# A change to a kernel

A Trainium2 kernel in raw Bass. Each change is traced through the code before it is run; then its result is given, and at the end why.

## The inputs

From the reference program:

~~~python
D_MODEL = 1024
BATCH = 1
SEQ = 512
DEPTH = 1
HEAD_DIM = 64
SB_HEADS = 8
SB_WIDTH = SB_HEADS * HEAD_DIM
RW_HEADS = 8
RW_WIDTH = RW_HEADS * HEAD_DIM
DECAY_LORA = 64
ICLR_LORA = 64
GATE_LORA = 160
N_BRANCHES = 2
SHIFT_WIDTH = 3 * RW_WIDTH + DECAY_LORA + ICLR_LORA + GATE_LORA
IN_COLS = 3 * SB_WIDTH + SHIFT_WIDTH + N_BRANCHES * D_MODEL
N_GROUPS = 4
EXPERTS_PER_GROUP = 8
N_EXPERTS = N_GROUPS * EXPERTS_PER_GROUP
TOP_K_IN_GROUP = 2
D_EXPERT = 512
Q_BLOCK = 128
NORM_EPS = 1e-6
GN_EPS = 64e-5
L2_EPS = 1e-12
kernel_name = 'hybrid_stickbreak_rwkv7_hmoe_block'
_drawn_inputs = setup_inputs
def setup_inputs(seed: int = 0) -> dict:
    key = jax.random.key(seed)
    ks = jax.random.split(key, 32)
    f32 = jnp.float32
    L = DEPTH
    def nrm(k, shape, scale):
        return jax.random.normal(k, shape, f32) * scale
    return {
        'x': nrm(ks[0], (BATCH, SEQ, D_MODEL), 1.0),
        'c': nrm(ks[1], (BATCH, D_MODEL), 1.0),
        'w_mod': nrm(ks[2], (L, D_MODEL, 6 * D_MODEL), 0.5 * D_MODEL ** -0.5),
        'b_mod': nrm(ks[3], (L, 6 * D_MODEL), 0.01),
        'norm_gains': 1.0 + nrm(ks[4], (L, 4, D_MODEL), 0.02),
        'w_in': nrm(ks[5], (L, D_MODEL, IN_COLS), D_MODEL ** -0.5),
        'gate_bias': nrm(ks[6], (L, N_BRANCHES * D_MODEL), 0.01),
        'shift_mu': jax.random.uniform(ks[7], (L, SHIFT_WIDTH), f32),
        'w0': nrm(ks[8], (L, RW_WIDTH), 0.5),
        'w_decay_up': nrm(ks[9], (L, DECAY_LORA, RW_WIDTH), 0.5 * DECAY_LORA ** -0.5),
        'a0': nrm(ks[10], (L, RW_WIDTH), 0.1),
        'w_iclr_up': nrm(ks[11], (L, ICLR_LORA, RW_WIDTH), ICLR_LORA ** -0.5),
        'w_gate_up': nrm(ks[12], (L, GATE_LORA, RW_WIDTH), GATE_LORA ** -0.5),
        'k_k': 0.85 + nrm(ks[13], (L, RW_WIDTH), 0.05),
        'k_a': 1.0 + nrm(ks[14], (L, RW_WIDTH), 0.05),
        'r_k': nrm(ks[15], (L, RW_HEADS, HEAD_DIM), 0.1),
        'lnx_w': 1.0 + nrm(ks[16], (L, RW_WIDTH), 0.02),
        'lnx_b': nrm(ks[17], (L, RW_WIDTH), 0.01),
        'w_o_sb': nrm(ks[18], (L, SB_WIDTH, D_MODEL), SB_WIDTH ** -0.5),
        'w_o_rw': nrm(ks[19], (L, RW_WIDTH, D_MODEL), RW_WIDTH ** -0.5),
        'w_out': nrm(ks[20], (L, D_MODEL, D_MODEL), D_MODEL ** -0.5),
        'w_group': nrm(ks[21], (L, D_MODEL, N_GROUPS), D_MODEL ** -0.5),
        'w_router': nrm(ks[22], (L, D_MODEL, N_EXPERTS), D_MODEL ** -0.5),
        'w_up1': nrm(ks[23], (L, N_EXPERTS, D_MODEL, D_EXPERT), D_MODEL ** -0.5),
        'w_up3': nrm(ks[24], (L, N_EXPERTS, D_MODEL, D_EXPERT), D_MODEL ** -0.5),
        'w_down': nrm(ks[25], (L, N_EXPERTS, D_EXPERT, D_MODEL), D_EXPERT ** -0.5),
    }
def setup_inputs(seed=0):
    import zlib
    import numpy as np
    out = dict(_drawn_inputs(seed))
    spreads = {}
    factors = {'gate_bias': 7.372, 'k_k': 4.407, 'lnx_w': 3.122, 'lnx_b': 8.0}
    for name, (base, spread) in spreads.items():
        noise = np.random.default_rng([zlib.crc32(name.encode()), seed]).standard_normal(out[name].shape)
        drawn = base * np.exp(spread * noise) if base else spread * noise
        out[name] = __import__('jax').numpy.asarray(drawn.astype(out[name].dtype))
    for name, factor in factors.items():
        out[name] = (out[name] * factor).astype(out[name].dtype)
    return out
~~~

## The kernel

This version passes the check below. Parts that the changes do not touch are left out, as marked.

~~~python
from contextlib import ExitStack
import numpy as np
import concourse.bass as bass
from concourse import mybir
F32 = mybir.dt.float32
F32R = mybir.dt.float32r
I32 = mybir.dt.int32
ALU = mybir.AluOpType
ACT = mybir.ActivationFunctionType
AX = mybir.AxisListType.X
P = 128
T = 512
D = 1024
KD = D // P
NT = T // P
# ... lines 16 to 21 left out
E = 32
EG = 8
NG = 4
CAP = 64
NSET = 3
LOOPED = 30
MAXO = 18
LAST = LOOPED + MAXO
MAXB = LAST + E - LOOPED
# ... lines 31 to 91 left out
def build(nc, x, c, w_mod, b_mod, gains, w_in, gate_bias, shift_mu, w0, w_decay_up, a0, w_iclr_up, w_gate_up,
# ... lines 93 to 95 left out
    with ctx:
# ... lines 97 to 105 left out
        with (nc.sbuf_tensor("results", [P, D], F32R) as yo, nc.sbuf_tensor("key_rows", [P, 2, T], F32) as key_rows,
              nc.sbuf_tensor("key_diagonals", [P, 2, NT, P], F32) as key_diag):
            pass
        with nc.sbuf_tensor("h2_tiles", [P, 2, D], F32) as h2tok:
            pass
        h_lo_first = sb("h_lower_first", [P, 6, T], F32R)
        with (nc.sbuf_tensor("w_upper", [P, 3, KD, P], F32R) as w_hi, nc.sbuf_tensor("h_lower_last", [P, 2, T], F32R) as h_lo_last,
              nc.sbuf_tensor("w_lower1", [P, 4096], F32R) as w_lo1, nc.sbuf_tensor("w_lower2", [P, 4096], F32R) as w_lo2,
              nc.sbuf_tensor("between0", [P, 6 * 2048], F32), nc.sbuf_tensor("wo1_lower", [P, KD, T], F32R) as wo1_lower,
              nc.sbuf_tensor("between1", [P, 7 * 2048], F32), nc.sbuf_tensor("h_upper", [P, KD, T], F32R) as h_hi):
            pass
        with nc.sbuf_tensor("m_lower", [P, KD, T], F32R) as m_lower:
            pass
        with (nc.sbuf_tensor("over0", [P, 4096], F32), nc.sbuf_tensor("wo0_lower", [P, KD, 512], F32R) as wo0_lower,
              nc.sbuf_tensor("over1", [P, 4096 + 1024], F32), nc.sbuf_tensor("m_upper0", [P, 2, 512], F32R) as m_upper0,
              nc.sbuf_tensor("beside_rows", [P, 2048], F32), nc.sbuf_tensor("m_upper2", [P, 4, 512], F32R) as m_upper2,
              nc.sbuf_tensor("over2", [P, 6 * 2048], F32), nc.sbuf_tensor("wo0_upper0", [P, 4, 512], F32R) as wo0_upper0,
              nc.sbuf_tensor("over3", [P, 2048], F32), nc.sbuf_tensor("wo0_upper1", [P, 4, 512], F32R) as wo0_upper1,
              nc.sbuf_tensor("over4", [P, 2048], F32), nc.sbuf_tensor("m_upper1", [P, 2, 512], F32R) as m_upper1,
              nc.sbuf_tensor("over5", [P, 3072], F32), nc.sbuf_tensor("wo1_upper", [P, KD, 512], F32R) as wo1_upper):
            pass
        with (nc.sbuf_tensor("on0", [P, 3 * 4096 + 2048], F32), nc.sbuf_tensor("orw_upper0", [P, 2, D], F32R) as orw_upper0,
              nc.sbuf_tensor("on1", [P, 6 * 2048], F32), nc.sbuf_tensor("orw_upper1", [P, 2, D], F32R) as orw_upper1,
              nc.sbuf_tensor("on2", [P, 2048], F32), nc.sbuf_tensor("y_lower", [P, FT, T], F32R) as y_lo,
              nc.sbuf_tensor("on3", [P, 3 * 2048], F32), nc.sbuf_tensor("orw_lower1", [P, 2, D], F32R) as orw_lower1):
            pass
        ring = sb("ring", [P, 3, 4096])
        with nc.sbuf_tensor("under_gates", [P, 2 * 2048], F32), nc.sbuf_tensor("gate_upper", [P, 2, KD, P], F32R) as gate_hi:
            pass
        with nc.sbuf_tensor("below", [P, 10 * 2048], F32), nc.sbuf_tensor("sp_parts", [P, 4, ZW], F32R) as sp_parts:
            pass
        with nc.sbuf_tensor("under_back", [P, 12 * 2048 + 512], F32), nc.sbuf_tensor("back", [P, NSET, T], F32R) as back:
# ... lines 138 to 142 left out
        with nc.sbuf_tensor("h_lower_kept", [P, 2, T], F32R) as h_kept:
# ... lines 144 to 149 left out
        SAs = sb("SAs", [P, 2, FT * HD])
        rt = sb("rt", [P, 2048 // 4])
# ... lines 152 to 154 left out
        nblk_i = sb("nblk_i", [1, 24], I32)
        ps = ctx.enter_context(nc.psum_tensor("ps", [P, 8, 512], F32))
        psf = ps[:, :, :].rearrange("p b n -> p (b n)")
        def K(name):
            a, w = CONST[name]
            return cst[:, a:a + w]
        def V(name, i=None, n=1):
            a, w = PAR[name]
            return par[:, a:a + w] if i is None else par[:, a + i:a + i + n]
        def S(i, n=1):
            return arena[:, i:i + n, :].rearrange("p a b -> p (a b)")
# ... lines 166 to 180 left out
        AR = S(s_AR, 2).rearrange("p (f c a t) -> p f c a t", f=FT, c=NCH, a=2)
# ... lines 182 to 190 left out
        rows = S(s_rows, 2).rearrange("p (m n) -> p m n", m=4)
# ... lines 192 to 217 left out
        hrow = [S(14, 1)[:, 512 * u:512 * u + 512] for u in range(NSET)]
        hgT = S(12, 1)[:, 0:512].rearrange("p (k s) -> p k s", k=KD)
# ... lines 220 to 223 left out
        key, w_slot, w_now, std2 = route2[:, 0:2 * NT], route2[:, 8:8 + MAXB], route2[:, 64:64 + NSET], route2[:, 72:72 + NT]
# ... lines 225 to 237 left out
            return ps[:, FIN_BANK[t]:FIN_BANK[t] + 2, :]
        def up_pair(u, k):
            if u == 0:
                return ring[:, 0:2, 512 * k:512 * k + 512]
            q, o = k // 4, 512 * (k % 4)
            first, step = ((8, 2), (0, 15))[u - 1]
            return arena[:, first + q:first + q + step + 1:step, o:o + 512]
# ... lines 245 to 251 stand in the diff
        silp_ready, mod_done, wr_in = sem("silp_ready"), sem("mod_done"), sem("wr_in")
        prow_zero, rows_in, rows_turned = sem("prow_zero"), sem("rows_in"), sem("rows_turned")
        consts_in, params_in, lora_in, x_in = sem("consts_in"), sem("params_in"), sem("lora_in"), sem("x_in")
        ring_in = [sem(f"place{i}_in") for i in range(7)]
        dve_chunk = sem("dve_chunk")
        act_link, dve_link = sem("act_link"), sem("dve_link")
        acc_ready, modcol_done, modcol_ready = sem("acc_ready"), sem("modcol_done"), sem("modcol_ready")
# ... lines 259 to 289 left out
        modc_turned, rows_moved = sem("modc_turned"), sem("rows_moved")
        register_pass = sem("register_pass")
        y_done, rstd1, x1_ready, rstd2, x1T_done, x1T_evac = (sem(n) for n in (
            "y_done", "rstd1", "x1_ready", "rstd2", "x1T_done", "x1T_evac"))
        half_squared = sem("half_squared")
        h2_moved, table_ready = sem("h2_moved"), sem("table_ready")
        logit_done, gsum_ready, oh_ready, rank_done, factor_ready, table_done, route_ready = (sem(n) for n in (
# ... lines 297 to 299 left out
        zeroed, idx_link = sem("zeroed"), sem("idx_link")
        w_now_ready, back_step = sem("w_now_ready"), sem("back_step")
        back_done, back_added, yo_upper, x1_back = (sem(n) for n in (
            "back_done", "back_added", "yo_upper", "x1_back"))
        hg_done, hg_ready, up_done, sil_ready, hid_ready, ht_done, ht_ready, down_done, yo_ready = (sem(n) for n in (
# ... lines 305 to 307 left out
        BACK_BANK, FIN_BANK = (4, 6, 4, 6), (4, 6, 0, 2)
# ... lines 309 to 340 left out
        before = {}
# ... lines 342 to 367 left out
        def ring_place(n):
            if slot_of[n] >= 5:
                return S({5: 6, 6: 11}[slot_of[n]], 2)
            at = {3: 4096, 4: 4096 + 2048}.get(slot_of[n], 4096 * slot_of[n])
# ... lines 372 to 420 left out
        def _(sp):
            sp.wait_ge(params_in, 16 * N_SMALL)
            for n, (name, src, width, sl) in enumerate(chunk_table):
# ... lines 424 to 440 left out
                if name == "WO0":
                    sp.wait_ge(sb_gated, KD)
                    sp.wait_ge(rows_moved, 16)
                    for m in range(4):
                        if m in (0, 3):
                            sp.dma_start(rows[:, 0, :] if m == 0 else row_out, mod_dram[m, :].partition_broadcast(P)).then_inc(rows_moved, 16)
                        else:
                            sp.dma_start(V(("SH1", "A1")[m - 1]), mod_dram[m, :].rearrange("(p k) -> p k", k=KD)).then_inc(rows_moved, 16)
# ... lines 449 to 463 left out
            load_first(1, 1)
            sp.wait_ge(y_done, 2 * NT)
            load_expert(sp, 0, 0, 0)
            load_expert(sp, 0, 1, 0)
            load_expert(sp, 1, 1, 1)
            sp.wait_ge(x1_ready, 2 * NT)
# ... lines 470 to 476 stand in the diff
                    sp.wait_ge(up_half, NSET * it + (u + 1))
                    load_expert(sp, u, 0, NSET * it + (NSET + u))
                    sp.wait_ge(up_done, NSET * it + (u + 1))
                    load_expert(sp, u, 1, NSET * it + (NSET + u))
                    sp.wait_ge(down_done, NSET * it + (u + 1))
                    load_expert(sp, u, 2, NSET * it + (NSET + u))
            sp.wait_ge(route_ready, 1)
            n_over = sp.value_load(nblk_i[0:1, 1:2], min_val=0, max_val=MAXO // NSET)
            with sp.If(n_over > 0):
                with sp.Fori(0, n_over) as it:
                    for u in range(NSET):
                        e = sp.value_load(nblk_i[0:1, bass.ds(NSET * it + 2 + u, 1)], min_val=0, max_val=E - 1)
                        sp.wait_ge(up_half, NSET * it + (LOOPED + u + 1 - NSET))
                        load_expert(sp, u, 0, e)
                        sp.wait_ge(up_done, NSET * it + (LOOPED + u + 1 - NSET))
                        load_expert(sp, u, 1, e)
                        sp.wait_ge(down_done, NSET * it + (LOOPED + u + 1 - NSET))
# ... lines 494 to 497 left out
            again = sp.value_load(nblk_i[0:1, 20:21], min_val=LOOPED // NSET - 1, max_val=(LOOPED + MAXO) // NSET - 1)
            for u in range(E - LOOPED):
                sp.wait_ge(up_half, NSET * again + (u + 1))
                sp.sem_inc(register_pass, 1)
                load_expert(sp, u, 0, LOOPED + u)
                sp.wait_ge(up_done, NSET * again + (u + 1))
                sp.sem_inc(register_pass, 1)
                load_expert(sp, u, 1, LOOPED + u)
                sp.wait_ge(down_done, NSET * again + (u + 1))
                sp.sem_inc(register_pass, 1)
                load_expert(sp, u, 2, LOOPED + u)
            sp.wait_ge(up_done, NSET * again + NSET)
            sp.sem_inc(register_pass, 1)
            for t in range(NT):
                sp.dma_start(x1_stored[t], h2_dram[P * t:P * t + P, :]).then_inc(h2_moved, 16)
# ... lines 513 to 520 left out
        def _(pool):
# ... lines 522 to 562 left out
                nc.gpsimd.tensor_tensor(orw_lo[k], whole_k, orw_hi[k].bitcast(F32), ALU.subtract).then_inc(w_split, 1)
            def output_weight_lower(half, k):
                pool.wait_ge(w_rounded, W_ROUNDED + KD * half + k + 1)
                nc.gpsimd.tensor_tensor(wo_lo[half][k], chunk(("WO1", "WO0")[half], KD)[:, k, :], wo_hi[half][k].bitcast(F32), ALU.subtract).then_inc(w_split, 1)
            for k in range(KD):
                output_weight_lower(0, k)
            for k in range(KD):
# ... lines 570 to 577 stand in the diff
                    out=hrow[u], out_offset=None, in_=h2_dram.rearrange("t (j n) -> (t j) n", j=2),
# ... lines 579 to 592 stand in the diff
                    nc.gpsimd.tensor_copy(idx_now[:, u:u + 1], idx_i[:, bass.ds(NSET * it + (NSET + u), 1)]).then_inc(idx_link, 1)
                    pool.wait_ge(idx_link, NSET * it + (u + 1))
                    pool.sem_inc(register_pass, 1)
                    gather_rows(u, idx_now[:, u:u + 1])
                    pool.wait_ge(yo_ready, NSET * it + (u + 1))
                    nc.gpsimd.tensor_copy(w_now[:, u:u + 1], w_slot[:, bass.ds(NSET * it + (NSET + u), 1)]).then_inc(w_now_ready, 1)
            for u in range(E - LOOPED):
                pool.wait_ge(hg_done, NSET * again + (u + 1))
                pool.sem_inc(register_pass, 1)
                gather_rows(u, idx_i[:, LAST + u:LAST + u + 1])
            pool.wait_ge(h2_moved, 2 * 16 * NT)
# ... lines 604 to 610 left out
        def _(act):
            links = [0]
            def link(ins):
                links[0] += 1
                ins.then_inc(act_link, 1)
                act.wait_ge(act_link, links[0])
# ... lines 617 to 643 left out
            A(V("rs", 8, 4), V("ss", 0, 4), ACT.Exp, scale=-0.5).then_inc(rstd0, 1)
            act.wait_ge(mod_done, 1)
            def weight_upper(n):
# ... lines 647 to 650 left out
                A(upper(n), chunk(name, KD)[:, ks, cols], ACT.Copy).then_inc(w_rounded, 1)
            weight_upper(0)
            weight_upper(1)
            for k in range(KD):
# ... lines 655 to 657 left out
                if k % 2 == 0:
                    act.wait_ge(xT_done, k + 1)
                    A(h_first[:, k, :], ps[:, X_BANK[k], :], ACT.Identity, scale=V("A1", k), bias=V("SH1", k)).then_inc(xT_even, 1)
# ... lines 661 to 663 left out
                A(h_hi[:, k, :], h_first[:, k, :], ACT.Copy).then_inc(h_rounded, 1)
# ... lines 665 to 780 left out
            for n in range(5 * FT):
                w_out_of_psum(n)
                if n % FT == FT - 1:
                    output_evac(n // FT + 3)
                    if n // FT < 3:
                        at = slice(2 * (n // FT), 2 * (n // FT) + 2)
# ... lines 787 to 800 left out
            for b in range(4):
                act.wait_ge(hp_done, 2 * (b // 2) + 2)
                for f0 in range(2):
                    first = 4 * (b // 2) + (b + f0) % 2
# ... lines 805 to 815 left out
            def gate_evac(n):
                act.wait_ge(mix_done, 2 * KD + n + 1)
                A(gates_rw[:, n, :], ps[:, 2 + n % 2, :], ACT.Sigmoid, bias=V("gb", KD + n)).then_inc(gr_evac, 1)
            for cc in range(NCH):
# ... lines 820 to 822 left out
                A(SAs[:, cc % 2, :].rearrange("p (g b v) -> p g b v", b=2, v=HD),
                  ps[:, 4:6, 256:384].rearrange("p b (g v) -> p g b v", v=HD), ACT.Copy).then_inc(sa_evac, 1)
                act.wait_ge(yc_done, cc + 1)
                for a in (0, HD):
                    A(S4(s_y)[a:a + HD, :, C * cc:C * cc + C],
                      ps[HD - a:2 * HD - a, 7 if cc % 2 else 0, 0:256].rearrange("p (f t) -> p f t", f=FT),
                      ACT.Copy).then_inc(yc_evac, 1)
# ... lines 830 to 839 left out
            for f in range(FT):
# ... lines 841 to 843 left out
                A(norm, norm, ACT.Exp, scale=-0.5).then_inc(gn_rstd, 1)
            for f in range(FT):
                act.wait_ge(yrw_ready, f + 1)
                A(y_hi[f], S4(s_y)[:, f, :], ACT.Copy).then_inc(h_rounded, 1)
# ... lines 848 to 850 left out
            def output_weight_upper(half, k):
                A(wo_hi[half][k], chunk(("WO1", "WO0")[half], KD)[:, k, :], ACT.Copy).then_inc(w_rounded, 1)
            arrived(act, "WO1")
            for k in range(KD):
                output_weight_upper(0, k)
                act.wait_ge(merged_ready, k + 1)
                A(m_hi[k], merged[:, k, :], ACT.Copy).then_inc(h_rounded, 1)
# ... lines 858 to 862 left out
            for t in range(NT):
                act.wait_ge(y_done, t + 1)
                link(A(squares[:, 0:512], ps[:, t, :], ACT.Square, accum_out=V("ss", t)))
                A(V("ss", t), V("ss", t), ACT.Identity, scale=1.0 / D, bias=eps_rms).then_inc(half_squared, 1)
            for t in range(NT):
# ... lines 868 to 871 left out
                A(V("rs", 4 + t), V("ss", 4 + t), ACT.Exp, scale=-0.5).then_inc(rstd1, 1)
                act.wait_ge(x1_ready, 2 * t + 2)
                if t == NT - 1:
                    act.wait_ge(x1T_done, NT + 1)
                    A(x1T[:, t % 2, 0:4, :], ps[:, 2, :].rearrange("p (k t) -> p k t", k=4), ACT.Copy).then_inc(x1T_evac, 1)
                link(A(squares, x1[:, t, :], ACT.Square, accum_out=V("ss", 8 + t)))
                link(A(V("ss", 8 + t), V("ss", 8 + t), ACT.Ln, scale=1.0 / D, bias=eps_rms))
                A(V("rs", 8 + t), V("ss", 8 + t), ACT.Exp, scale=-0.5).then_inc(rstd2, 1)
                if t < NT - 1:
                    act.wait_ge(x1T_done, t + 1)
                    A(x1T[:, t % 2, :, :], psf[:, 1024 * (t % 2):1024 * (t % 2) + D].rearrange("p (k t) -> p k t", k=KD),
                      ACT.Copy).then_inc(x1T_evac, 1)
                act.wait_ge(rstd2, t + 1)
                if t >= 2:
                    act.wait_ge(h2_moved, 16 * t)
                link(A(halves_of(h2tok[:, t % 2, :]), by_halves(x1[:, t, :]), ACT.Copy, scale=V("rs", 8 + t)))
                act.dma_start(h2_dram[P * t:P * t + P, :], h2tok[:, t % 2, :]).then_inc(h2_moved, 16)
            act.wait_ge(oh_ready, 2)
            A(rt[:, 16:32], rt[:, 0:16], ACT.Exp)
# ... lines 891 to 900 stand in the diff
                if final:
                    nc.scalar.preload_act_table_set("natural_log_exp_and_others")
                if loaded is not None:
                    act.wait_ge(w_now_ready, loaded)
                act.wait_ge(down_done, blocks)
                for a, h in ((0, 0), (HD, 512)):
                    last = A(yo[a:a + HD, h:h + 512], ps[a:a + HD, DOWN_BANK, :], ACT.Copy, scale=weight[a:a + HD, :])
                    if final or a:
                        last.then_inc(yo_upper, 1)
# ... lines 910 to 915 stand in the diff
            expert_act(NSET * again + (NSET + 1), w_slot[:, LAST:LAST + 1])
            expert_act(NSET * again + (NSET + 2), w_slot[:, LAST + 1:LAST + 2], final=True)
            act.wait_ge(h2_moved, 2 * 16 * NT)
            for t in range(NT):
                if t < 2:
                    A(row_order(x1_rows[t]), in_row_order(x1_stored[t]), ACT.Copy, scale=std2[:, t:t + 1]).then_inc(x1_ready, 1)
# ... lines 922 to 926 left out
                A(V("rs", 12 + t), V("ss", 12 + t), ACT.Exp, scale=-0.5).then_inc(fin_rstd, 1)
        @block.vector
        def _(dve):
            links = [0]
            def link(ins):
                links[0] += 1
                ins.then_inc(dve_link, 1)
                dve.wait_ge(dve_link, links[0])
            TT, TS, STT, CP = (nc.vector.tensor_tensor, nc.vector.tensor_scalar, nc.vector.scalar_tensor_tensor,
# ... lines 936 to 943 left out
            def mod_rows_out(j):
                dve.wait_ge(mod_done, j + 1)
                row, half = EARLY[j] // 2, EARLY[j] % 2
                CP(acc_e[:, row, 512 * half:512 * half + 512], ps[:, 5 + j % 2, :]).then_inc(acc_ready, 1)
# ... lines 948 to 967 left out
            for t in range(NT):
                TS(xn[:, t, :], xin[:, t, :], V("rs", 8 + t), None, ALU.mult).then_inc(xn_ready, 1)
# ... lines 970 to 972 left out
            CP(par[:, PAR["bmod"][0]:PAR["bmod"][0] + 3 * KD], ps[:, 7, 2 * P:2 * P + 3 * KD]).then_inc(par_ready, 1)
            mod_rows_out(1)
            dve.wait_ge(par_ready, 1)
            def modulation_columns(half):
                at = 4 * half
# ... lines 978 to 980 left out
                STT(V("A1", at, 4), V("A1", at, 4), 1.0, V("g0", at, 4), ALU.add, ALU.mult).then_inc(modcol_ready, 1)
            def odd_rows(half):
                dve.wait_ge(modcol_ready, half + 1)
                for k in (4 * half + 1, 4 * half + 3):
                    dve.wait_ge(xT_done, k + 1)
                    TS(h_first[:, k, :], ps[:, X_BANK[k], :], V("A1", k), V("SH1", k), ALU.mult, ALU.add).then_inc(xT_odd, 1)
# ... lines 987 to 1022 left out
                    ins = nc.vector.tensor_tensor_scan(S4(s_cum)[:, f, sl], K("ones")[:, 0:C], S4(s_sig)[:, f, sl], 0.0,
                                                       ALU.mult, ALU.add)
# ... lines 1025 to 1188 left out
            dve.wait_ge(rows_moved, 80)
# ... lines 1190 to 1197 left out
            io = K("iota64").rearrange("p (o n) -> p o n", o=1)
            o1 = lambda a: a.rearrange("p (t o) -> p t o", o=1)
            R = rview
            ohg, tmg = R(144, 16, 4), R(160, 16, 4)
            gmax, i_g, m1, m2, i1, i2 = (o1(rt[:, a:a + 4]) for a in (40, 44, 48, 52, 56, 60))
            ml, tme, oh1, oh2, oh = (R(a, 128, 4) for a in (176, 304, 432, 560, 688))
# ... lines 1204 to 1206 left out
            def choose(t0):
# ... lines 1208 to 1228 left out
                TT(of(oh), of(oh1), of(oh2), ALU.add).then_inc(oh_ready, 1)
            for t in range(NT):
# ... lines 1231 to 1239 left out
                STT(x1[:, t, 512:1024], y_late[:, t, :], V("rs", 4 + t), x1[:, t, 512:1024], ALU.mult, ALU.add).then_inc(x1_ready, 1)
                STT(x1[:, t, 0:512], y, V("rs", 4 + t), x1[:, t, 0:512], ALU.mult, ALU.add).then_inc(x1_ready, 1)
            dve.wait_ge(x1T_done, NT)
            CP(x1T[:, (NT - 1) % 2, 4:KD, :], ps[:, 3, :].rearrange("p (k t) -> p k t", k=4)).then_inc(x1T_evac, 1)
            dve.wait_ge(rstd2, NT)
            logits_out(2)
            link(logits_out(3))
            choose(2)
            turn = rt[:, 248:248 + 2 * NT]
            place = rt[:, 200 + 2 * NT * 5:200 + 2 * NT * 6]
            i12 = rt[:, 56:64]
            STT(turn.rearrange("p (c t) -> p c t", c=2), i_g.rearrange("p t o -> p o t").broadcast_to((P, 2, NT)), -float(EG),
# ... lines 1252 to 1259 stand in the diff
                    K("m64")[:, 1:8].rearrange("p (m o) -> p m o", o=1).broadcast_to((P, 7, E)), ALU.is_gt))
            link(nc.vector.tensor_reduce(nov.rearrange("p (e o) -> p e o", o=1), cmp7.rearrange("p m e -> p e m"), AX, ALU.add))
            link(nc.vector.tensor_tensor_scan(ends, K("ones")[:, 0:E], nov, float(LOOPED), ALU.mult, ALU.add))
            link(TT(base, ends, nov, ALU.subtract))
            N2 = 2 * NT
            oh12, tm12 = R(432, 256, N2), R(1680, 256, N2)
            rk_, bs_, q_, blk_, rr = (rt[:, 200 + N2 * a:200 + N2 * a + N2] for a in range(5))
            by_choice = lambda a: a.rearrange("p (c t) e -> p c (t e)", c=2)
# ... lines 1268 to 1274 stand in the diff
                    K("m64")[:, 1:8].rearrange("p (o m) -> p o m", o=1).broadcast_to((P, N2, 7)), ALU.is_ge))
            link(nc.vector.tensor_reduce(o1(q_), c7, AX, ALU.add))
            link(STT(blk_, bs_, -1.0, q_, ALU.add, ALU.add))
            link(TT(blk_, blk_, place, ALU.subtract))
            link(STT(blk_, q_, 0.0, blk_, ALU.is_gt, ALU.mult))
            TT(blk_, blk_, place, ALU.add)
            link(STT(rk_, turn, 2.0, rk_, ALU.mult, ALU.add))
            link(STT(rr, q_, -float(CAP), rk_, ALU.mult, ALU.add))
# ... lines 1283 to 1293 stand in the diff
            link(STT(key, blk_, float(CAP), rr, ALU.mult, ALU.add))
            for c in range(2):
                TT(key_diag[:, c], ident3.broadcast_to((P, NT, P)), o1(key[:, NT * c:NT * c + NT]).broadcast_to((P, NT, P)),
                   ALU.mult).then_inc(factor_ready, 1)
            def rows_turned_in(count):
                dve.wait_ge(hg_done, count)
                for k in range(KD):
# ... lines 1301 to 1325 stand in the diff
            link(STT(rt[:, 68:72], rt[:, 36:40], 1.0, rt[:, 64:68], ALU.add, ALU.mult))
# ... lines 1327 to 1334 stand in the diff
            def yo_lower(blocks, weight, final=False):
                dve.wait_ge(yo_upper, blocks)
                for a, h in ((0, 0), (HD, 512)):
                    o = HD - a
                    if final and a:
                        last.then_inc(yo_ready, 1)
                        dve.wait_ge(yo_upper, blocks + 1)
# ... lines 1342 to 1345 left out
            def back_rows(u, turn):
                b, slot = back[:, u, :], slot_key[:, u:u + 1]
                if u == 0:
                    dve.wait_ge(back_step, turn_steps * turn + 1)
                TS(b, key_rows[:, 0, :], slot, None, ALU.is_equal).then_inc(back_step, 1)
                dve.wait_ge(back_step, turn_steps * turn + (2 * u + 2))
                STT(b, key_rows[:, 1, :], slot, b.bitcast(F32), ALU.is_equal, ALU.add).then_inc(back_step, 1)
                if u == NSET - 1:
                    dve.wait_ge(back_step, turn_steps * turn + turn_steps)
                    TS(slot_key, slot_key, float(NSET * CAP), None, ALU.add).then_inc(back_step, 1)
            def expert_dve(before, rows, weight, first=False, last=False):
# ... lines 1357 to 1368 stand in the diff
                if not last:
                    rows_turned_in(before + 2)
                if not first:
# ... lines 1372 to 1388 stand in the diff
            def back_rows_last(u):
                b, slot = back[:, u, :], K("slot")[:, NSET + u:NSET + u + 1]
                link(TS(b, key_rows[:, 0, :], slot, None, ALU.is_equal))
                STT(b, key_rows[:, 1, :], slot, b.bitcast(F32), ALU.is_equal, ALU.add)
            for u in range(E - LOOPED):
                expert_dve(NSET * again + (NSET + u), lambda: back_rows_last(u), w_slot[:, LAST + u:LAST + u + 1],
# ... lines 1395 to 1419 left out
        def _(pe):
# ... lines 1421 to 1524 left out
            for n in range(len(proj_tiles), N_UNITS):
                pe.wait_ge(w_split, n + 1)
                for kk in range(2):
                    k = 2 * (n - len(proj_tiles)) + kk
                    hi, lo = upper(n)[:, kk, :], lower(n)[:, kk, :]
                    for t in range(NT):
                        at, b = slice(P * t, P * t + P), banks[t]
# ... lines 1532 to 1725 left out
            for cc in range(NCH):
                at = 256 * (cc % 4 // 2)
# ... lines 1728 to 1736 left out
            for cc in range(NCH):
# ... lines 1738 to 1764 left out
                for f in range(FT):
                    for step in range(3):
                        for a in (0, HD):
                            if step < 2 and cc < NCH - 1:
                                turn, rows_, cols = (tok[s_Bt], sa, slice(HD * f, HD * f + HD)) if step == 0 else (
# ... lines 1770 to 1774 left out
                            if step > 0 or cc:
                                turn, moved = ((cur[:, HD * f:HD * f + HD], AR[:, f, cc, 1, :]),
# ... lines 1777 to 1782 left out
            for f in range(FT):
                mm(ps[:, GN_BANK[f], :], K("blk"), S4(s_y)[:, f, :], start=True, stop=True).then_inc(gn_sum, 1)
            pe.wait_ge(st_evac, NCH - 1)
            pe.wait_ge(zc_evac, NCH)
            for f in range(FT):
                pe.wait_ge(gn_sq, f + 1)
                pe.wait_ge(yrw_mean, f + 1)
                mm(ps[:, GN_BANK[4 + f], :], K("blk"), S4(s_y2)[:, f, :], start=True, stop=True).then_inc(gn_sqsum, 1)
# ... lines 1791 to 1793 left out
            for f in range(KD):
# ... lines 1795 to 1798 left out
                for k in range(FT):
# ... lines 1800 to 1802 left out
                    at = slice(P * f, P * f + P)
# ... lines 1804 to 1807 left out
            def transposes_x1(t):
                if t:
                    pe.wait_ge(x1T_evac, t)
                for half in (1, 0):
# ... lines 1812 to 1814 left out
                    if t == NT - 1 or half == 0:
                        last.then_inc(x1T_done, 1)
# ... lines 1817 to 1822 left out
            def output_products(half, t, k):
# ... lines 1824 to 1826 left out
                at, bank = slice(P * t, P * t + P), 4 * half + t
# ... lines 1828 to 1843 left out
            def idle_products(count):
                for _ in range(count):
                    mm(ps[:, 1, :], K("ones"), cst[:, 0:512], start=True, stop=True, skip_group_check=True)
# ... lines 1847 to 1851 left out
            oh = rview(688, 128, 4)
            def ranks(t0):
                pe.wait_ge(oh_ready, t0 // 2 + 1)
                mm(ps[:, 4, E * t0:E * (t0 + 2)], K("before"), oh[:, t0:t0 + 2, :], start=(t0 == 0), stop=False, skip_group_check=True)
                for q in (t0, t0 + 1):
                    last = mm(ps[:, 4, E * (q + 1):E * (NT + 1)].rearrange("p (t e) -> p t e", e=E), K("ones"),
                              oh[:, q:q + 1, :].broadcast_to((P, NT - q, E)), start=False, stop=(q == NT - 1), skip_group_check=True)
# ... lines 1859 to 1880 stand in the diff
                turned(u)
            def turned(u):
                hv = hrow[u].rearrange("p (q k) -> p k q", k=KD // 2)
                for k in range(KD // 2):
                    last = tr(ps[:, 0, P * k:P * k + P], hv[:, k, :], ident)
                last.then_inc(hg_done, 1)
            def send_back(u, t, bank):
                for h in range(2):
# ... lines 1889 to 1897 stand in the diff
                            pe.wait_ge(yo_ready, before)
                            pe.wait_ge(back_added, NT * before - 3)
                            for t in range(2):
                                send_back((u - 1) % NSET, t, BACK_BANK[t]).then_inc(back_done, 1)
                        pe.wait_ge(w_in_sem[u][1], it * 32 + 32)
                    for hf in range(2):
                        last = mm(ps[64 * hf:64 * hf + 64, UP_BANK, :].rearrange("p (m n) -> p m n", m=2), hgT[:, k, :],
                                  up_pair(u, k)[:, :, 256 * hf:256 * hf + 256], start=(k == 0), stop=(k == KD - 1))
                last.then_inc(up_done, 1)
            def expert_down(u, it, before):
                pe.wait_ge(hid_ready, NSET * it + (u + 1))
# ... lines 1909 to 1911 left out
                if before is not None:
                    pe.wait_ge(back_added, NT * before - 1)
                    for t in (2, 3):
                        send_back((u - 1) % NSET, t, BACK_BANK[t]).then_inc(back_done, 1)
                pe.wait_ge(ht_ready, NSET * it + (u + 1))
                pe.wait_ge(w_in_sem[u][2], it * down_in(u) + down_in(u))
                hv2 = hidT.rearrange("p (j h s) -> p j h s", j=2, h=2)
                for k in range(4):
                    wd = eset_down[u][k // 2].rearrange("p (k n) -> p k n", k=2)
                    for hf in range(2):
                        last = mm(ps[64 * hf:64 * hf + 64, DOWN_BANK, :], hv2[:, k % 2, k // 2, :],
                                  wd[:, k % 2, 512 * hf:512 * hf + 512], start=(k == 0), stop=(k == 3))
                last.then_inc(down_done, 1)
            def slot_weights():
                for c in range(2):
                    ohr = rview(1168 + 256 * c, 256, 4)
                    for t in range(NT):
                        pe.wait_ge(factor_ready, 2 * NT + 3 + NT * c + t + 1)
                        for hf in range(2):
# ... lines 1931 to 1949 stand in the diff
            again = pe.value_load(nblk_i[0:1, 20:21], min_val=LOOPED // NSET - 1, max_val=(LOOPED + MAXO) // NSET - 1)
            with pe.Fori(0, again) as it:
                for u in range(NSET):
                    expert(u, it + 1, NSET * it + (NSET + u))
            expert(0, again + 1, NSET * again + NSET)
            expert(1, again + 1, NSET * again + (NSET + 1), last=True)
# ... lines 1956 to 1961 left out
            pe.wait_ge(back_added, NT * NSET * again + (NT * (NSET + 1) + 1))
            pe.sem_inc(register_pass, 1)
            carried_sums(0)
            pe.wait_ge(yo_ready, NSET * again + (NSET + 2))
# ... lines 1966 to 1968 left out
            pe.wait_ge(yo_ready, NSET * again + (NSET + 3))
# ... lines 1970 to 1993 left out
~~~

## The check

Each version is built for the chip and then run in the instruction-level simulator with its race detector on. The run must end, and the outputs must be finite and agree with the reference within bounds. A version can fail by a data race, a semaphore race, a deadlock, NaN or inf, wrong values, a read of memory that it has not written, or a refusal by the build. The simulator fills memory that was never written with NaN and refuses most reads of bytes that still belong to an earlier tile.

## Change 1, to the kernel above

~~~diff
--- before.py
+++ after.py
@@ -245,7 +245,8 @@
         row_out = raw[:, :, :].rearrange("p a n -> p (a n)")[:, 0:D]
         rsc = S(12, 1)
         selb = S(13, 1)[:, 0:2 * NT * MAXB].rearrange("p (c t b) -> p c t b", c=2, t=NT)
-        ovb = S(13, 1)[:, 400:400 + MAXO * E].rearrange("p (m e) -> p m e", e=E)
+        picked = S(13, 1)[:, 1024:1280].rearrange("p (t s) -> p t s", t=NT)
+        ovb = S(13, 1)[:, 1280:1280 + MAXO * E].rearrange("p (m e) -> p m e", e=E)
         def rview(a, n, t):
             return rsc[:, a:a + n].rearrange("p (t n) -> p t n", t=t)
         fin_sq = S(2)[:, 0:D]
@@ -470,7 +471,7 @@
             load_first(0, 0)
             load_first_down(0)
             sp.wait_ge(logit_done, NT)
-            sp.wait_ge(rows_moved, 16 * 5 + 2)
+            sp.wait_ge(rows_moved, 16 * 5 + 1)
             load_first(1, 0)
             with sp.Fori(0, LOOPED // NSET - 1) as it:
                 for u in range(NSET):
@@ -570,8 +571,11 @@
                 output_weight_lower(1, k)
             pool.wait_ge(x1_ready, 2 * NT)
             nc.gpsimd.memset(S(14)[:, 0:512 * NSET], 0.0).then_inc(zeroed, 1)
+            pool.wait_ge(h2_moved, 16 * NT)
+            pool.wait_ge(table_done, 1)
+            nc.gpsimd.memset(S(3), 0.0)
+            nc.gpsimd.memset(S(4), 0.0).then_inc(zeroed, 1)
             pool.wait_ge(zeroed, 1)
-            pool.wait_ge(h2_moved, 16 * NT)
             pool.wait_ge(table_ready, 1)
             def gather_rows(u, index):
                 nc.gpsimd.indirect_dma_start(
@@ -579,14 +583,10 @@
                     in_offset=bass.IndirectOffsetOnAxis(ap=index, axis=0), bounds_check=2 * T - 1, oob_is_err=False).then_inc(hrow_in[u], 16)
             for u in range(1, NSET):
                 gather_rows(u, idx_i[:, u:u + 1])
+            pool.wait_ge(table_ready, 2)
+            nc.gpsimd.tensor_copy(w_now, w_slot[:, 0:NSET]).then_inc(w_now_ready, NSET)
             pool.wait_ge(route_ready, 1)
             again = pool.value_load(nblk_i[0:1, 20:21], min_val=LOOPED // NSET - 1, max_val=(LOOPED + MAXO) // NSET - 1)
-            pool.wait_ge(x1T_done, NT + 1)
-            pool.wait_ge(table_done, 2)
-            nc.gpsimd.memset(S(3), 0.0)
-            nc.gpsimd.memset(S(4), 0.0).then_inc(zeroed, 1)
-            pool.wait_ge(table_ready, 2)
-            nc.gpsimd.tensor_copy(w_now, w_slot[:, 0:NSET]).then_inc(w_now_ready, NSET)
             with pool.Fori(0, again) as it:
                 for u in range(NSET):
                     pool.wait_ge(hg_done, NSET * it + (u + 1))
@@ -891,10 +891,13 @@
             A(rt[:, 36:40], rt[:, 32:36], ACT.Exp).then_inc(gsum_ready, 1)
             act.wait_ge(zeroed, 1)
             act.wait_ge(table_done, 1)
-            A(hrow[0][0:CAP, :], ps[0:CAP, 0, :], ACT.Copy).then_inc(rows_moved, 1)
-            act.wait_ge(route_ready, 1)
+            A(hrow[0], ps[:, 0, :], ACT.Copy).then_inc(rows_moved, 1)
+            act.wait_ge(factor_ready, 2)
+            act.wait_ge(hg_done, 1)
+            for k in range(KD):
+                at = P * (k % 4) + CAP * (k // 4)
+                A(hgT[:, k, :], ps[:, 0, at:at + CAP], ACT.Identity, scale=V("A1", k), bias=V("SH1", k)).then_inc(hg_ready, 1)
             nc.scalar.preload_act_table_set("silu_and_others")
-            again = act.value_load(nblk_i[0:1, 20:21], min_val=LOOPED // NSET - 1, max_val=(LOOPED + MAXO) // NSET - 1)
             def expert_act(blocks, weight, loaded=None, final=False):
                 act.wait_ge(up_done, blocks)
                 A(sil, ps[:, UP_BANK, 0:256], ACT.Silu).then_inc(sil_ready, 1)
@@ -910,6 +913,8 @@
             act.wait_ge(h2_moved, 16 * NT)
             for u in range(NSET):
                 expert_act(u + 1, w_now[:, u:u + 1], NSET)
+            act.wait_ge(route_ready, 1)
+            again = act.value_load(nblk_i[0:1, 20:21], min_val=LOOPED // NSET - 1, max_val=(LOOPED + MAXO) // NSET - 1)
             with act.Fori(0, again) as it:
                 for u in range(NSET):
                     expert_act(NSET * it + (NSET + u + 1), w_now[:, u:u + 1], NSET * it + (NSET + u + 1))
@@ -1252,8 +1257,14 @@
                 i12.rearrange("p (c t) -> p c t", c=2), ALU.mult, ALU.add)
             link(TS(place, i12, float(LOOPED), float(MAXO), ALU.is_ge, ALU.mult))
             link(TT(place, place, i12, ALU.add))
+            of_first = rt[:, 440:440 + NT]
+            dve.wait_ge(oh_ready, 2)
+            link(TT(o1(of_first), oh[:, :, 0:1], o1(V("rs", 8, NT)), ALU.mult))
             dve.wait_ge(rank_done, 1)
             rk_all, cnt = ps[:, 4, 0:NT * E], ps[:, 4, NT * E:NT * E + E]
+            rank_first = rk_all.rearrange("p (t e) -> p t e", e=E)[:, :, 0:1]
+            link(TT(picked, io[:, :, 0:CAP].broadcast_to((P, NT, CAP)), rank_first.broadcast_to((P, NT, CAP)), ALU.is_equal))
+            TT(picked, picked, o1(of_first).broadcast_to((P, NT, CAP)), ALU.mult).then_inc(factor_ready, 1)
             nov, ends, base = rt[:, 104:136], rt[:, 136:168], rt[:, 168:200]
             cmp7 = R(944, 7 * E, 7)
             link(TT(cmp7, cnt.rearrange("p (o e) -> p o e", o=1).broadcast_to((P, 7, E)),
@@ -1268,7 +1279,8 @@
             link(TT(by_choice(tm12), rk_all.rearrange("p (o n) -> p o n", o=1).broadcast_to((P, 2, NT * E)),
                     by_choice(oh12), ALU.mult))
             link(nc.vector.tensor_reduce(o1(rk_), tm12, AX, ALU.add))
-            link(TT(tm12, oh12, base.rearrange("p (o e) -> p o e", o=1).broadcast_to((P, N2, E)), ALU.mult))
+            TT(tm12, oh12, base.rearrange("p (o e) -> p o e", o=1).broadcast_to((P, N2, E)), ALU.mult).then_inc(factor_ready, 1)
+            dve.wait_ge(factor_ready, 2)
             link(nc.vector.tensor_reduce(o1(bs_), tm12, AX, ALU.add))
             c7 = R(944, 7 * N2, N2)
             link(TT(c7, o1(rk_).broadcast_to((P, N2, 7)),
@@ -1283,11 +1295,6 @@
             link(TS(turn, rr, float(CAP), -float(CAP), ALU.is_ge, ALU.mult))
             link(TT(rr, rr, turn, ALU.add))
             link(TT(R(1168, 512, N2), io[:, :, 0:CAP].broadcast_to((P, N2, CAP)), o1(rr).broadcast_to((P, N2, CAP)), ALU.is_equal))
-            in_first = rt[:, 440:448]
-            link(STT(in_first.rearrange("p (c t) -> p c t", c=2), blk_.rearrange("p (c t) -> p c t", c=2), 0.0,
-                     V("rs", 8, NT).rearrange("p (o t) -> p o t", o=1).broadcast_to((P, 2, NT)), ALU.is_equal, ALU.mult))
-            link(TT(R(512, 512, N2), R(1168, 512, N2), o1(in_first).broadcast_to((P, N2, CAP)), ALU.mult))
-            TT(rsc[:, 1680:1936], rsc[:, 512:768], rsc[:, 768:1024], ALU.add).then_inc(factor_ready, 1)
             ohb = selb.rearrange("p c t b -> p (c t) b")
             for i in range(N2):
                 TS(ohb[:, i, :], K("iota64")[:, 0:MAXB], blk_[:, i:i + 1], K("dest")[:, i:i + 1], ALU.is_equal, ALU.mult).then_inc(factor_ready, 1)
@@ -1301,25 +1308,22 @@
                     at = P * (k % 4) + CAP * (k // 4)
                     last = TS(hgT[:, k, :], ps[:, 0, at:at + CAP], V("A1", k), V("SH1", k), ALU.mult, ALU.add)
                 last.then_inc(hg_ready, 1)
-            dve.wait_ge(zeroed, 1)
-            dve.wait_ge(table_done, 1)
-            CP(hrow[0][CAP:P, :], ps[CAP:P, 0, :]).then_inc(rows_moved, 1)
             dve.wait_ge(table_done, 2)
             TS(idx_i[:, :], ps[:, 3, 0:MAXB], nowhere, None, ALU.add).then_inc(table_ready, 1)
-            ov = ovb
-            b18 = K("blk18")[0:1, :].rearrange("p (m o) -> p m o", o=1).broadcast_to((1, MAXO, E))
-            link(TT(ov[0:1], ends[0:1].rearrange("p (o e) -> p o e", o=1).broadcast_to((1, MAXO, E)), b18, ALU.is_le))
-            over_e = rt[0:1, 260:260 + MAXO]
-            link(nc.vector.tensor_reduce(over_e.rearrange("p (m o) -> p m o", o=1), ov[0:1], AX, ALU.add))
-            rows_turned_in(1)
-            link(TS(over_e, over_e, float(E - 1), None, ALU.min))
-            link(CP(nblk_i[0:1, 2:2 + MAXO], over_e))
-            lt6 = rt[0:1, 280:280 + MAXO // NSET]
-            link(TT(lt6, K("blk18")[0:1, 0:MAXO:NSET], ends[0:1, E - 1:E].broadcast_to((1, MAXO // NSET)), ALU.is_lt))
-            link(nc.vector.tensor_reduce(rt[0:1, 288:289], lt6, AX, ALU.add))
-            link(CP(nblk_i[0:1, 1:2], rt[0:1, 288:289]))
-            link(TS(nblk_i[0:1, 0:1], rt[0:1, 288:289], float(LOOPED // NSET), None, ALU.add))
-            TS(nblk_i[0:1, 20:21], rt[0:1, 288:289], float(LOOPED // NSET - 1), None, ALU.add).then_inc(route_ready, 1)
+            def blocks_over():
+                ov = ovb
+                b18 = K("blk18")[0:1, :].rearrange("p (m o) -> p m o", o=1).broadcast_to((1, MAXO, E))
+                link(TT(ov[0:1], ends[0:1].rearrange("p (o e) -> p o e", o=1).broadcast_to((1, MAXO, E)), b18, ALU.is_le))
+                over_e = rt[0:1, 260:260 + MAXO]
+                link(nc.vector.tensor_reduce(over_e.rearrange("p (m o) -> p m o", o=1), ov[0:1], AX, ALU.add))
+                link(TS(over_e, over_e, float(E - 1), None, ALU.min))
+                link(CP(nblk_i[0:1, 2:2 + MAXO], over_e))
+                lt6 = rt[0:1, 280:280 + MAXO // NSET]
+                link(TT(lt6, K("blk18")[0:1, 0:MAXO:NSET], ends[0:1, E - 1:E].broadcast_to((1, MAXO // NSET)), ALU.is_lt))
+                link(nc.vector.tensor_reduce(rt[0:1, 288:289], lt6, AX, ALU.add))
+                link(CP(nblk_i[0:1, 1:2], rt[0:1, 288:289]))
+                link(TS(nblk_i[0:1, 0:1], rt[0:1, 288:289], float(LOOPED // NSET), None, ALU.add))
+                TS(nblk_i[0:1, 20:21], rt[0:1, 288:289], float(LOOPED // NSET - 1), None, ALU.add).then_inc(route_ready, 1)
             dve.wait_ge(gsum_ready, 1)
             gs = o1(rt[:, 64:68])
             link(nc.vector.tensor_reduce(gs, rt[:, 16:32].rearrange("p (t n) -> p t n", t=NT), AX, ALU.add))
@@ -1327,8 +1331,6 @@
             link(nc.vector.reciprocal(routf[:, 0:4], rt[:, 68:72]))
             link(TT(routf[:, 4:8], routf[:, 0:4], rt[:, 36:40], ALU.mult))
             CP(slot_key, K("slot")[:, 0:NSET]).then_inc(back_step, 1)
-            dve.wait_ge(route_ready, 1)
-            again = dve.value_load(nblk_i[0:1, 20:21], min_val=LOOPED // NSET - 1, max_val=(LOOPED + MAXO) // NSET - 1)
             def add_back(t, sent):
                 dve.wait_ge(back_done, sent)
                 TT(two_banks(acc[:, t, :]), two_banks(acc[:, t, :]), ps[:, BACK_BANK[t]:BACK_BANK[t] + 2, :], ALU.add).then_inc(back_added, 1)
@@ -1357,12 +1359,15 @@
                 if not first:
                     add_back(0, NT * before - 3)
                     add_back(1, NT * before - 2)
-                rows()
+                    rows()
                 dve.wait_ge(sil_ready, before + 1)
                 TT(hid, sil, ps[:, UP_BANK, 256:512], ALU.mult).then_inc(hid_ready, 1)
                 dve.wait_ge(ht_done, before + 1)
                 CP(hidT, ps[:, 1, 0:256]).then_inc(ht_ready, 1)
                 if first:
+                    dve.wait_ge(table_done, 3)
+                    dve.wait_ge(h2_moved, 16 * NT)
+                    CP(key_rows[:, :, :], ps[:, BACK_BANK[1]:BACK_BANK[1] + 2, :]).then_inc(back_added, 1)
                     dve.wait_ge(table_done, 4)
                     CP(w_slot, ps[:, BACK_BANK[0], 0:MAXB]).then_inc(table_ready, 1)
                     dve.wait_ge(table_ready, 2)
@@ -1372,17 +1377,19 @@
                     add_back(2, NT * before - 1)
                     add_back(3, NT * before)
                 yo_lower(before + 1, weight, last)
+                if first:
+                    dve.wait_ge(back_added, 1)
+                    rows()
+                    blocks_over()
+                    dve.wait_ge(zeroed, 2)
             nc.vector.reciprocal(std2, V("rs", 8, NT))
             ohw = selw.rearrange("p c t b -> p (c t) b")
             for i in range(N2):
                 TS(ohw[:, i, :], K("iota64")[:, 0:MAXB], blk_[:, i:i + 1], routf[:, i:i + 1], ALU.is_equal, ALU.mult).then_inc(factor_ready, 1)
-            dve.wait_ge(table_done, 3)
-            dve.wait_ge(h2_moved, 16 * NT)
-            CP(key_rows[:, :, :], ps[:, BACK_BANK[1]:BACK_BANK[1] + 2, :]).then_inc(back_added, 1)
-            dve.wait_ge(back_added, 1)
-            dve.wait_ge(zeroed, 2)
             for u in range(NSET):
                 expert_dve(u, lambda: back_rows(u, 0), w_now[:, u:u + 1], first=(u == 0))
+            dve.wait_ge(route_ready, 1)
+            again = dve.value_load(nblk_i[0:1, 20:21], min_val=LOOPED // NSET - 1, max_val=(LOOPED + MAXO) // NSET - 1)
             with dve.Fori(0, again) as it:
                 for u in range(NSET):
                     expert_dve(NSET * it + (NSET + u), lambda: back_rows(u, it + 1), w_now[:, u:u + 1])
@@ -1859,22 +1866,23 @@
                 return last
             ranks(0)
             ranks(2).then_inc(rank_done, 1)
-            idle_products(7)
+            idle_products(1)
             pe.wait_ge(factor_ready, 1)
-            picked = rview(1680, 256, 4)
             for t in range(NT):
                 for h in range(2):
                     last = mm(ps[CAP * h:CAP * h + CAP, 0, :].rearrange("p (q k) -> p q k", k=KD // 2), picked[:, t, :],
                               by_halves(x1[:, t, :])[:, h], start=(t == 0), stop=(t == NT - 1))
             last.then_inc(table_done, 1)
-            for ch in range(2):
-                ohr = rview(1168 + 256 * ch, 256, 4)
-                for t in range(NT):
-                    pe.wait_ge(factor_ready, 1 + NT * ch + t + 1)
-                    for hf in range(2):
-                        last = mm(ps[64 * hf:64 * hf + 64, 3, 0:MAXB], ohr[:, t, :], selb[:, ch, t, :], start=(ch == 0 and t == 0),
-                                  stop=(ch == 1 and t == NT - 1))
-            last.then_inc(table_done, 1)
+            idle_products(1)
+            def index_products():
+                for ch in range(2):
+                    ohr = rview(1168 + 256 * ch, 256, 4)
+                    for t in range(NT):
+                        pe.wait_ge(factor_ready, 2 + NT * ch + t + 1)
+                        for hf in range(2):
+                            last = mm(ps[64 * hf:64 * hf + 64, 3, 0:MAXB], ohr[:, t, :], selb[:, ch, t, :], start=(ch == 0 and t == 0),
+                                      stop=(ch == 1 and t == NT - 1))
+                last.then_inc(table_done, 1)
             def turn_rows(u, count):
                 pe.wait_ge(hrow_in[u], count * 16)
                 pe.sem_inc(register_pass, 1)
@@ -1889,9 +1897,14 @@
                     ins = mm(ps[:, bank + h, :], back[:, u, P * t:P * t + P], yo[:, 512 * h:512 * h + 512], start=True, stop=True)
                 return ins
             def expert_up(u, it, before):
-                pe.wait_ge(hg_ready, NSET * it + (u + 1))
+                if before is not None:
+                    pe.wait_ge(hg_ready, NSET * it + (u + KD))
                 pe.wait_ge(w_in_sem[u][0], it * 32 + 32)
                 for k in range(KD):
+                    if before is None:
+                        pe.wait_ge(hg_ready, k + 1)
+                        if k == 3:
+                            index_products()
                     if k == KD // 2:
                         last.then_inc(up_half, 1)
                         if before is not None:
@@ -1931,19 +1944,23 @@
                             last = mm(ps[64 * hf:64 * hf + 64, BACK_BANK[0], 0:MAXB], ohr[:, t, :], selw[:, c, t, :],
                                       start=(c == 0 and t == 0), stop=(c == 1 and t == NT - 1))
                 last.then_inc(table_done, 1)
-            pe.wait_ge(rows_moved, 16 * 5 + 2)
+            def key_products():
+                for c in range(2):
+                    pe.wait_ge(factor_ready, 2 * NT + 2 + c + 1)
+                    last = mm(ps[:, BACK_BANK[1] + c, :], K("ones"), key_diag[:, c].rearrange("p t q -> p (t q)"), start=True, stop=True)
+                last.then_inc(table_done, 1)
+            pe.wait_ge(rows_moved, 16 * 5 + 1)
             turned(0)
-            for c in range(2):
-                pe.wait_ge(factor_ready, 2 * NT + 1 + c + 1)
-                last = mm(ps[:, BACK_BANK[1] + c, :], K("ones"), key_diag[:, c].rearrange("p t q -> p (t q)"), start=True, stop=True)
-            last.then_inc(table_done, 1)
             def expert(u, turn, before, last=False):
                 expert_up(u, turn, before)
                 if before is None:
+                    key_products()
                     slot_weights()
-                if not last:
+                elif not last:
                     turn_rows((u + 1) % NSET, turn + 1)
                 expert_down(u, turn, before)
+                if before is None:
+                    turn_rows((u + 1) % NSET, turn + 1)
             for u in range(NSET):
                 expert(u, 0, u if u else None)
             pe.wait_ge(route_ready, 1)
~~~

### Trace

1. Hunks in order.
 - Views: `picked` moves to `S(13,1)[:, 1024:1280]`; `ovb` moves to 1280 and up.
 - SP: `rows_moved` target 82 becomes 81.
 - Pool: the memsets of S(3) and S(4) move up behind `h2_moved` and `table_done` 1; the `w_now` copy moves before `route_ready`; the `x1T_done` and `table_done` 2 waits go.
 - ACT: copies all of bank 0 to `hrow[0]`, then makes the first `hgT` itself, eight `hg_ready` increments; `again` is loaded later.
 - DVE: `of_first` and `picked` are built straight after the ranks; `tm12` now increments `factor_ready`; the old `in_first` chain and its increment go; `blocks_over`, the `key_rows` copy, the `zeroed` wait and `again` move into or after the first expert.
 - PE: `idle_products` counts; `index_products` runs inside the first `expert_up`; `key_products` and `slot_weights` run after it; the first `turn_rows` moves behind `expert_down`.

2. Views. MAXO = 18, LAST = 48, MAXB = 50. `selb` is 2·4·50 = 400 columns, `picked` is 1024 to 1280, `ovb` is 1280 + 576 = 1856, inside one 2048-column slab. The three are disjoint.

3. `rows_moved`. The DMAs account for 80, since DVE waits for `rows_moved, 80`. One ACT increment makes 81, because the DVE half-copy was removed. SP and PE both ask for 16·5 + 1 = 81. The counts agree.

4. The `picked` chain. `of_first` is linked, the `is_equal` product is linked, and the last multiply gives `factor_ready` 1. `rank_done` precedes the read of bank 4. The `of_first` operand `oh` is guarded by `oh_ready` 2. PE waits for `factor_ready` 1 and then reads `picked`. The write and read use the same name and the same bytes.

5. `hg_ready`. ACT waits for `hg_done` 1 and gives 1 to 8. The first `expert_up` waits for `k + 1`, from 1 to 8. DVE's `rows_turned_in` gives one each: 9 for expert 1, 10 for expert 2. The new wait is `NSET * it + (u + KD)`: u=1, it=0 gives 9; u=2 gives 10; u=0, it=1 gives 11. These agree.

6. Does the first expert deadlock? PE at k = 3 enters `index_products`, which needs `factor_ready` 3 and up; DVE reaches those before waiting for `table_done` 2. Then DVE's `expert_dve` waits for `sil_ready`, which follows `up_done`. `key_products` gives `table_done` 3 and `slot_weights` gives 4, before `expert_down` waits for `hid_ready`. DVE emits `hid_ready` and `ht_ready` before it asks for `table_done` 3. `rows_turned_in(2)` waits for `hg_done` 2, which PE gives after `expert_down`, and `expert_down` needs only `hid_ready` 1 and `ht_ready` 1 from DVE. No cycle appears. `route_ready` comes from `blocks_over` at the end of that first expert; ACT and PE ask for it after their three peeled experts, and Pool after its first two gathers and the `w_now` copy. Pool's u = 0 gather lies behind `route_ready`, which does not depend on it.

7. `table_done`: picked products 1, index products 2, key products 3, slot weights 4. DVE waits for 2 before `idx_i`, 3 before `key_rows`, 4 before `w_slot`. PE issues them in that order, and the Trainium skill states on its TensorE page that matmuls complete in program order. This closes.

8. `factor_ready` over the new code, by hand. `picked` gives 1. `tm12` gives 2. The `ohb` loop has N2 = 8 trips and gives 3 to 10. The two `key_diag` multiplies give 11 and 12. The `ohw` loop over `selw` gives 13 to 20: i = 0 is 13, i = 4 is 17, i = 7 is 20.

9. The waits for them. `index_products` asks for `2 + NT * ch + t + 1`: first 3, last 10, which matches `ohb`. `key_products` asks for `2 * NT + 2 + c + 1`: 11 and 12, which matches `key_diag`. ACT asks for 2 before `hgT`, satisfied by `tm12`. The wait of `slot_weights` stands outside every hunk and stays `pe.wait_ge(factor_ready, 2 * NT + 3 + NT * c + t + 1)`: c=0, t=0 gives 12; c=1, t=0 gives 16; c=1, t=3 gives 19.

10. Is 12 enough for `selw[:, 0, 0, :]`? In the code before the change, the increments were 1 (`picked`), 2 to 9 (`ohb`), 10 and 11 (`key_diag`), then 12 to 19 (`ohw`), so 12 was exact. The change adds one increment ahead of them and raises the other two PE formulas by one, but not this one. In the new count 12 is the second `key_diag` multiply. The matmul with `selw[:, c, t, :]` for slice i therefore waits only until slice i − 1 has been written: 16 covers i = 3 while slice 4 is read, and 19 covers i = 6 while slice 7 is read.

11. Does some other wait order PE behind `ohw`? Before `slot_weights` PE has waited for `hg_ready` (ACT's eight), the weight DMAs, `factor_ready` up to 12 and `rows_moved`. None follows a DVE write of `selw`. DVE, after `key_diag`, waits for `table_done` 2, writes `idx_i`, runs the `gs` links and the reciprocals, and only then starts `ohw`. `table_done` 2 is itself given by PE at k = 3 of the same `expert_up`, so DVE starts that chain while PE runs the remaining products. DVE may be ahead or behind; nothing decides it, and for the last slice no later PE wait intervenes before the read.

12. Could the slack be a same-engine matter? No: the writer is VectorE and the reader TensorE, and the Trainium skill's architecture page says engines run in parallel and synchronise only through semaphores. The read of SBUF `selw` against its write is unordered for all eight slices.

13. Remaining places, briefly. `key_rows` is copied under `table_done` 3 with `back_added` 1, and `rows()` follows a wait for it. The zeroed S(3) and S(4) are covered by DVE's `zeroed` 2 wait at the end of the first expert, before any `add_back`. `w_now` is copied by Pool under `table_ready` 2, and ACT waits for `w_now_ready` NSET. These close.

14. Weighing. The layout, `hg_ready`, `table_done` and `rows_moved` counts hold. The `slot_weights` wait is one short on every schedule, so the eight `selw` reads lack an order against their writes. If PE ran far ahead, old bytes could also be read, but the unordered pair exists whatever the timing. The forecast is a data race on `selw` between VectorE and TensorE.

Verdict before the run: it fails with a data race (chance of passing: 4 in 100).

### Result

The version failed with a data race.

~~~text
RaceCondition: Single-core race (core 0)
READ(SAs) without proper synchronization with prior op WRITE(SAs) which is DVE instruction #535, but this READ is only synchronized with DVE instructions through #527.
Prior Instruction I-2638 : DVE TensorScalarPtr out=[dt.float32@SAs_set:[[512, 128], [1, 50]]] in=[dt.float32@cst_set+1732:[[1835, 128], [1, 50]], dt.float32@rt_set+224:[[512, 128], [1, 1]], dt.float32@routf_set:[[16, 128], [1, 1]]] op0=AluOpType.is_equal reverse0=False op1=AluOpType.mult reverse1=False apply_transpose=False is_tensor_scalar_addr=False is_scalar_tensor_tensor=False is_tensor_tensor_scan=False negate_second_output=False  update:S[factor_ready]++1
Current Instruction I-6835 :  PE Matmult wait:S[factor_ready]>=12 out=[dt.float32@ps_set+2048:[[4096, 64], [1, 50]]] in=[dt.float32@SAs_set:[[512, 128], [1, 50]], dt.float32@arena_set+25744:[[34816, 128], [1, 64]]] start_tensor_calc=True stop_tensor_calc=False tile_size=(128, 64) tile_position=(0, 0) 
~~~

## Trying a fix

Step 10: `factor_ready>=12` in `slot_weights` stops at DVE #527; the `selw` write is #535, count 13. The base must be `2 * NT + 4`. Separately, the first `rows()` writes `back` after `yo_lower` signals `yo_ready`, PE's guard for `send_back`; it must precede `yo_lower`.

~~~diff
--- before.py
+++ after.py
@@ -1377,8 +1377,9 @@
                     add_back(2, NT * before - 1)
                     add_back(3, NT * before)
-                yo_lower(before + 1, weight, last)
                 if first:
                     dve.wait_ge(back_added, 1)
                     rows()
+                yo_lower(before + 1, weight, last)
+                if first:
                     blocks_over()
                     dve.wait_ge(zeroed, 2)
@@ -1940,5 +1941,5 @@
                     ohr = rview(1168 + 256 * c, 256, 4)
                     for t in range(NT):
-                        pe.wait_ge(factor_ready, 2 * NT + 3 + NT * c + t + 1)
+                        pe.wait_ge(factor_ready, 2 * NT + 4 + NT * c + t + 1)
                         for hf in range(2):
                             last = mm(ps[64 * hf:64 * hf + 64, BACK_BANK[0], 0:MAXB], ohr[:, t, :], selw[:, c, t, :],
~~~

The waits become 13 to 20, exactly the eight `ohw` increments, and all eight are issued before DVE enters the first expert. With `rows()` ahead of `yo_lower`, `yo_ready` 1 also covers `back[:, 0]`; the earlier `table_done` 4 wait still protects the slot products' operands in slab 12, which `back` overlays. Neither move adds a wait cycle. Left-out overlays of the moved `picked` and of S(3) and S(4) remain the main risk. Chance of passing: 85 in 100.

The patched version passed the check.

The run confirms that both edits together pass the check; the patched version was not run on a chip. The raised wait cures the race on `selw`. Moving `rows()` was not tested alone, and it gives up running the first `rows()` behind `yo_lower`. PE could instead wait for `back_step` 3 before the first `send_back`. That `back` overlays slab 12 rests on left-out lines, so it is likely only.

## Why change 1 failed

The rule is that a counted wait which alone orders a read behind a write must ask for at least the count which that write brings. The Trainium skill's architecture overview gives the ground: engines run in parallel and synchronise only through semaphores. Before the change the `ohw` multiplies brought `factor_ready` to 12 through 19, exactly what `slot_weights` asks for.

The second fault is by the code; no run reported it. A signal on one of DVE's compute instructions covers the write of its own instruction and DVE's writes issued before it, not those issued after it. `rows()` used to stand ahead of `yo_lower`, so `yo_ready` 1 covered `back[:, 0, :]`. The change put it behind, and neither `yo_ready` 1 nor `back_added` 1, which the `key_rows` copy brings, then follows those writes.

A chip is exposed too: PE may read old bytes.

The trace in hindsight. The forecast was right by the reported cause; steps 8 to 10 decided it. Recounted, with NT = 4, these hold, as do `hg_ready` 9, 10, 11 and `rows_moved` 81. Step 13 is incomplete: it follows `key_rows` into `rows()` but not PE's later read of `back`. There `back_rows` brings `back_step` to 2 and 3 after `yo_lower`, while PE waits for `yo_ready` 1, `back_added` 1 and `hg_ready` 9, none of which follows those writes. The patched version does not have that gap. The result agrees with step 11 that no other wait orders PE behind `ohw`.

To carry over. When an increment is inserted early in a counted semaphore, recompute every later wait on it, those outside the diff included. When a producer such as `rows()` moves behind an existing signal, check that each consumer still waits for a signal brought by the last of its writes or by something ordered after them.
